# A change to a kernel

A Trainium2 kernel in Tile. Each change is traced through the code before it is run; then its result is given, and at the end why.

## The inputs

From the reference program:

~~~python
D_MODEL = 1024
BATCH = 1
SEQ = 512
DEPTH = 1
CTX_LEN = 256
GRID_W = 64
N_MOD = 6
ADA_SCALE = 0.5
LN_EPS = 1e-5
DN_ALPHA = (2 * DEPTH) ** 0.25
DN_BETA = (8 * DEPTH) ** -0.25
SSD_HEADS = 8
SSD_HEAD_DIM = 64
SSD_INNER = SSD_HEADS * SSD_HEAD_DIM
SSD_GROUPS = 2
SSD_STATE = 128
SSD_CONV = 3
SSD_CHUNK = 128
SSD_XBC = SSD_INNER + 2 * SSD_GROUPS * SSD_STATE
RWKV_HEADS = 4
RWKV_HEAD_DIM = 64
RWKV_WIDTH = RWKV_HEADS * RWKV_HEAD_DIM
RWKV_DECAY_LORA = 64
RWKV_ICLR_LORA = 64
RWKV_GATE_LORA = 128
RWKV_COLS = 3 * RWKV_WIDTH + 2 * RWKV_DECAY_LORA + 2 * RWKV_ICLR_LORA + RWKV_GATE_LORA
RWKV_LNX_EPS = 64e-5
GLA_HEADS = 4
GLA_KEY_DIM = 32
GLA_VAL_DIM = 64
GLA_K_WIDTH = GLA_HEADS * GLA_KEY_DIM
GLA_V_WIDTH = GLA_HEADS * GLA_VAL_DIM
GLA_GATE_LORA = 16
GLA_GATE_NORMALIZER = 16.0
GLA_CHUNK = 16
MIX_WIDTH = SSD_INNER + RWKV_WIDTH + GLA_V_WIDTH
N_EXPERTS = 64
TOP_K = 8
N_GROUPS = 8
TOPK_GROUPS = 4
EXPERT_DIM = 256
SHARED_DIM = 256
ROUTED_SCALE = 2.5
def setup_inputs(seed=0):
    out = dict(first_inputs(seed))
    for name, value in second_inputs(seed + 1).items():
        if name != "x":
            out[name + "_2"] = value
    return out
def setup_inputs(seed=0):
    import zlib
    import numpy as np
    out = dict(_drawn_inputs(seed))
    spreads = {}
    factors = {'ssd_conv_b': 3.512,
     'ssd_d': 3.195,
     'rwkv_w2': 3.695,
     'rwkv_a0': 6.4,
     'rwkv_kk': 2.67,
     'rwkv_lnx_w': 3.084,
     'rwkv_lnx_b': 4.662,
     'gla_norm_w': 2.88,
     'g_subln_2': 3.53,
     'g_ffn_2': 2.874,
     'g_final_2': 2.796}
    for name, (base, spread) in spreads.items():
        noise = np.random.default_rng([zlib.crc32(name.encode()), seed]).standard_normal(out[name].shape)
        drawn = base * np.exp(spread * noise) if base else spread * noise
        out[name] = jnp.asarray(drawn.astype(out[name].dtype))
    for name, factor in factors.items():
        out[name] = (out[name] * factor).astype(out[name].dtype)
    return out
~~~

## The kernel

This version passes the check below. Parts that the changes do not touch are left out, as marked.

~~~python
import math
from collections import deque
from contextlib import ExitStack
import numpy as np
import concourse.bacc as bacc
import concourse.bass as bass
import concourse.tile as tile
from concourse import mybir
from concourse._compat import with_exitstack
from concourse.bass_utils import run_bass_kernel_spmd
F32 = mybir.dt.float32
F32R = mybir.dt.float32r
# ... lines 13 to 16 left out
OP = mybir.AluOpType
# ... lines 18 to 20 left out
P = 128
D = 1024
KT = D // P
T = 512
TC = 256
TA = T + TC
NT = T // P
# ... lines 28 to 36 left out
class Kernel:
    def __init__(self, ctx, tc, I, out, dbg=None):
        self.ctx, self.tc, self.nc, self.I, self.out = ctx, tc, tc.nc, I, out
        self.dbg = dbg
        self.nacc = 4
    def dump(self, name, ap):
        if self.dbg is not None:
            self.dbg(self.nc, name, ap)
    def pool(self, name, bufs=1, space=None, ctx=None, side=None):
        kw = {"space": space} if space is not None else {}
        if side is not None:
            kw["side"] = side
        if space != DRAM:
            kw["reuse_waits"] = "tile"
        return (ctx or self.ctx).enter_context(self.tc.tile_pool(name=name, bufs=bufs, **kw))
    def acc(self, name):
        return self.ps.tile([P, 512], F32, tag="acc", name=name, bufs=self.nacc)
    def sm(self, name):
        return self.ps.tile([P, 512], F32, tag="sm", name=name, bufs=4)
    def split(self, h, l, src):
        nc = self.nc
        nc.scalar.copy(h, src)
        nc.vector.tensor_tensor(l, src, h.bitcast(F32), OP.subtract)
    def mm3(self, out, ah, al, bh, bl, start, stop):
        mm = self.nc.tensor.matmul
        mm(out, ah, bh, start=start, stop=False)
        mm(out, ah, bl, start=False, stop=False)
        mm(out, al, bh, start=False, stop=stop)
    def rstd(self, out, var, scale, eps):
        nc = self.nc
        p, n = var.shape[0], var.free_size()
        nc.vector.tensor_scalar(out, var, scale, eps, OP.mult, OP.add)
        nc.gpsimd.tensor_tensor(out, out, self.mhalf[:p, :n], OP.pow)
    def ln_stats(self, pool, x, eps, tag):
        nc = self.nc
        st = pool.tile([P, 2, 6], F32, tag=tag + "st", name=tag + "st")
        mv = pool.tile([P, 2], F32, tag=tag + "mv", name=tag + "mv")
        for g in range(2):
            nc.vector.bn_stats(st[:, g, :], x[:, g * 512:(g + 1) * 512])
        nc.vector.bn_aggr(mv, st)
        rs = pool.tile([P, 1], F32, tag=tag + "rs", name=tag + "rs")
        self.rstd(rs, mv[:, 1:2], 1.0, eps)
        return mv[:, 0:1], rs
    def consts(self):
        nc = self.nc
        cp = self.cp = self.pool("const")
        c = cp.tile([P, CONST_COLS], F32, name="cst")
        nc.sync.dma_start(c, self.I["consts"])
        o = 0
        for name, n in CONSTS:
            setattr(self, name, c[:, o:o + n])
            o += n
        self.identb = cp.tile([P, P], BF16, name="identb")
        nc.vector.tensor_copy(self.identb, self.ident)
        self.identr = cp.tile([P, P], F32R, name="identr")
        nc.vector.tensor_copy(self.identr, self.ident)
        self.cs = cp.tile([P, 2, 8], F32, name="cs")
        self.x = cp.tile([P, NT, D], F32, name="x")
    def mixer_consts(self, ctx):
        nc = self.nc
        cm = self.pool("mconst", ctx=ctx)
        self.pcol = cm.tile([P, NPC], F32, name="pcol")
        nc.sync.dma_start(self.pcol, self.I["pcol"])
        nc.scalar.activation(self.cs.rearrange("p a k -> p (a k)"), self.pcol[:, 0:16], AF.Silu)
        c = cm.tile([P, MCONST_COLS], F32, name="mcst")
        o = 0
        for name, n in MCONSTS:
            setattr(self, name, c[:, o:o + n])
            o += n
        self.mask64 = [self.mask_f, self.mask_b]
        self.prow = cm.tile([P, NPR], F32, name="prow")
        self.lev = cm.tile([P, 2, 2, P], mybir.dt.uint8, name="lev")
        self.sc1 = cm.tile([P, 2, 8], F32, name="sc1")
        self.sh1 = cm.tile([P, 2, 8], F32, name="sh1")
        def rest(pool):
            nc.sync.dma_start(c, self.I["mconsts"])
            nc.sync.dma_start(self.prow, self.I["prow"].to_broadcast([P, NPR]))
            lf = pool.tile([P, 2 * 2 * P], F32, name="levf", bufs=1)
            nc.sync.dma_start(lf, self.I["levels"])
            nc.gpsimd.tensor_copy(self.lev.rearrange("p a b c -> p (a b c)"), lf)
        return rest
    def ada_load(self, n, w):
# ... lines 119 to 125 stand in the diff
        nc = self.nc
        pm = self.acc(f"adap{n}")
        for k in range(KT):
            nc.tensor.matmul(pm[:rows], self.cs[:, :rows, k], wt[:, k, :], start=(k == 0), stop=(k == KT - 1))
# ... lines 130 to 138 stand in the diff
                nc.tensor.matmul(pc[:, j * 2:j * 2 + 2], m[:, j * P:(j + 1) * P], self.ident[:2, :2], start=True, stop=True)
            pv = pc[:, :8].rearrange("p (j r) -> p r j", r=2)
            ks = slice(n % 2 * 4, n % 2 * 4 + 4)
            if n < 2:
                nc.vector.tensor_copy(self.sh1[:, :, ks], pv)
            else:
                nc.vector.tensor_scalar(self.sc1[:, :, ks], pv, 1.0, None, OP.add)
    def ada_rest(self, chunks, w):
        nc = self.nc
        for n in chunks:
            m = self.ada_chunk(n, *self.ada_load(n, w), 1)
            which, half = n // 2, n % 2
            if which == 4:
                nc.vector.tensor_scalar(m, m, 1.0, None, OP.add)
            nc.sync.dma_start(self.mods[which - 2:which - 1, half * 512:half * 512 + 512], m)
    def make_u(self, rest, prep, each):
        nc, I = self.nc, self.I
        V, G = nc.vector, nc.gpsimd
        up = self.up
        self.uh = up.tile([P, KT, TA], F32R, name="uh")
        self.ul = up.tile([P, KT, TA], F32R, name="ul")
        with ExitStack() as cx:
            lp = self.pool("lnp", bufs=2, ctx=cx, side="right")
            l1 = self.pool("lnp1", ctx=cx, side="right")
# ... lines 163 to 201 stand in the diff
        n = sum(n for _, n in W_IN[i:i + 1])
        if pool:
            raw = pool.tile([P, KT * n], F32, name=name + "r", bufs=1)
        else:
            raw = self.x.rearrange("p a n -> p (a n)")[:, i % 2 * 1920:][:, :KT * n]
        nc.sync.dma_start(raw, self.I["w_in1_pack"][:, o:o + KT * n])
        h = self.wp.tile([P, KT, 272], F32R, tag="wh", name=name + "h")[:, :, :n]
        l = self.wp.tile([P, KT, 272], F32R, tag="wl", name=name + "l")[:, :, :n]
        self.split(h, l, raw.rearrange("p (k n) -> p k n", k=KT))
        return h, l
    def feat(self, w, j, n, name, x_only):
        h, l = w
        px = self.acc(name + "x")
        res = [px[:n, :T]]
        for k in range(KT):
            self.mm3(px[:n, :T], h[:, k, j:j + n], l[:, k, j:j + n], self.uh[:, k, TC:], self.ul[:, k, TC:],
                     k == 0, k == KT - 1)
        if not x_only:
            pc = self.acc(name + "c")
            for k in range(KT):
                self.mm3(pc[:n, :TC], h[:, k, j:j + n], l[:, k, j:j + n], self.uh[:, k, :TC], self.ul[:, k, :TC],
                         k == 0, k == KT - 1)
            res.append(pc[:n, :TC])
        return res
    def toks(self, w, j, n, t, name, out=None):
        h, l = w
        pm = self.acc(name)[:, :n] if out is None else out
        s = slice(t * P, (t + 1) * P)
        for k in range(KT):
            self.mm3(pm, self.uh[:, k, s], self.ul[:, k, s], h[:, k, j:j + n], l[:, k, j:j + n], k == 0, k == KT - 1)
        return pm
    def project(self, cx, cs, rest):
        nc, I = self.nc, self.I
        mx = self.mx
        pc = self.pcol
        self.omx = mx.tile([P, 9], F32, name="omx")
        self.omc = mx.tile([P, 9], F32, name="omc")
        mu = [pc[:, PC["mu"] + s * 9:PC["mu"] + s * 9 + 9] for s in range(4)]
        self.mu = mu
        nc.vector.tensor_tensor(self.omc, mu[0], mu[1], OP.add)
        nc.vector.tensor_tensor(self.omx, mu[2], mu[3], OP.add)
        nc.vector.tensor_tensor(self.omx, self.omx, self.omc, OP.add)
        for o in (self.omc, self.omx):
            nc.vector.tensor_scalar(o, o, -1.0, 1.0, OP.mult, OP.add)
        self.kT = mx.tile([P, 2, TA], F32, name="kT")
        self.rT = mx.tile([P, 2, T], F32, name="rT")
        self.twT = mx.tile([P, TA], F32, name="twT")
# ... lines 249 to 256 stand in the diff
            (h, l), ps = first
            for m in range(2):
                j = slice(m * P, m * P + P)
                for pm, ts in zip(ps[m], (slice(TC, TA), slice(0, TC))):
                    self.mm3(pm[:, :ts.stop - ts.start], h[:, k, j], l[:, k, j], self.uh[:, k, ts], self.ul[:, k, ts], k == 0, k == KT - 1)
        self.make_u(rest, prep, each)
        ms = self.ms = self.pool("ms", ctx=cs, side="right")
        for m in range(2):
            self.shift(self.kT[:, m], [first[1][m][0], first[1][m][1][:, :TC]], 2 + m)
        w = self.wgran(1, "wwd")
        self.shift(self.twT, self.feat(w, 0, P, "pwd", False), 6)
        nc.scalar.activation(self.twT, self.twT, AF.Tanh)
        self.shift(self.adT, self.feat(w, P, P, "pad", False), 7)
        with ExitStack() as cx:
            vp = self.pool("vp", ctx=cx)
            w = self.wgran(2, "wv")
            vT = vp.tile([P, 2, TA], F32, name="vT")
            for m in range(2):
                self.shift(vT[:, m], self.feat(w, m * P, P, f"pv{m}", False), 4 + m)
            self.to_tok(self.v_tok, [vT[:, 0], vT[:, 1]], NTA)
        w = self.wgran(3, "wr")
        for m in range(2):
            self.shift(self.rT[:, m], self.feat(w, m * P, P, f"pr{m}", True), m)
        self.gdr = mx.tile([P, T], F32, name="gdr")
        self.gqT = ms.tile([P, T], F32, name="gqT")
        w = self.wgran(4, "wgd")
        self.shift(self.gdr, self.feat(w, 0, P, "pgd", True), 8)
        nc.scalar.activation(self.gdr, self.gdr, AF.Tanh, scale=0.5)
        nc.vector.tensor_scalar(self.gdr, self.gdr, 0.5, 0.5, OP.mult, OP.add)
        p = self.feat(w, P, P, "pgq", True)
        nc.scalar.activation(self.gqT, p[0], AF.Copy, scale=32 ** -0.5)
        self.xs_tok = ms.tile([P, NTA, 512], F32, name="xs_tok")
        self.b_tok = ms.tile([P, NTA, 256], F32, name="b_tok")
        self.bmT = ms.tile([P, 2, TA], F32, name="bmT")
        self.cmT = ms.tile([P, 2, T], F32, name="cmT")
        with ExitStack() as cx:
            xp = self.pool("xp", bufs=2, ctx=cx)
            for g in range(4):
                w = self.wgran(5 + g, f"wx{g}")
                xsT = None
                for m in range(2):
                    j = g * 2 + m
                    if g < 2:
                        if m == 0:
                            xsT = xp.tile([P, 2, TA], F32, tag="xsT", name=f"xsT{g}", bufs=1)
                        dst = xsT[:, m]
                    else:
                        dst = self.bmT[:, m] if g == 2 else self.cmT[:, m]
                    self.conv(xp, dst, self.feat(w, m * P, P, f"px{j}", g == 3), j)
                if g < 2:
                    self.to_tok(self.xs_tok[:, :, g * 256:g * 256 + 256], [xsT[:, 0], xsT[:, 1]], NTA)
                elif g == 2:
                    self.to_tok(self.b_tok, [self.bmT[:, 0], self.bmT[:, 1]], NTA)
        self.dtt = ms.tile([P, NTA, 16], F32, name="dtt")
        self.zs = ms.tile([P, NT, 512], F32, name="zs")
        self.gv = ms.tile([P, NTA, 256], F32, name="gv")
        self.ogs = ms.tile([P, NT, 256], F32, name="ogs")
        self.gkT = ms.tile([P, TA], F32, name="gkT")
        self.gdT = ms.tile([32, TA], F32, name="gdT")
        w = self.wgran(9, "wgv")
        for t in range(NTA):
            p = self.toks(w, 0, 272, t, f"pgv{t}")
            nc.scalar.copy(self.gv[:, t], p[:, :256])
            nc.vector.tensor_tensor(self.dtt[:, t], p[:, 256:272], self.prow[:, PR["dt_bias"]:PR["dt_bias"] + 16], OP.add)
        w = self.wgran(10, "wgk")
        p = self.feat(w, 0, P, "pgk", False)
        nc.scalar.copy(self.gkT[:, TC:], p[0])
        nc.scalar.copy(self.gkT[:, :TC], p[1])
        p = self.feat(w, P, 32, "pgdd", False)
        nc.scalar.copy(self.gdT[:, TC:], p[0])
        nc.scalar.copy(self.gdT[:, :TC], p[1])
        for g in range(2):
            w = self.wgran(11 + g, f"wz{g}")
            for t in range(NT):
                nc.scalar.activation(self.zs[:, t, g * 256:g * 256 + 256], self.toks(w, 0, 256, t + 2, f"pz{g}{t}"), AF.Silu)
        w = self.wgran(13, "wog")
        for t in range(NT):
            nc.scalar.activation(self.ogs[:, t], self.toks(w, 0, 256, t + 2, f"pog{t}"), AF.Silu)
    def shift(self, dst, p, j):
        nc = self.nc
# ... lines 337 to 340 left out
        nc.scalar.activation(dx, x, AF.Copy, scale=self.omx[:, j:j + 1])
# ... lines 342 to 346 left out
        if len(p) > 1:
            c, dc = p[1], dst[:, :TC]
            nc.scalar.activation(dc, c, AF.Copy, scale=self.omc[:, j:j + 1])
            stt(dc[:, 1:], c[:, :TC - 1], m[0], dc[:, 1:], OP.mult, OP.add)
            stt(dc[:, :TC - 1], c[:, 1:], m[1], dc[:, :TC - 1], OP.mult, OP.add)
    def conv(self, pool, dst, p, j):
# ... lines 353 to 357 left out
        for (x, o, n) in ((p[0], TC, T), (p[1], 0, TC)) if both else ((p[0], TC, T),):
            y = dst[:, o:o + n] if both else dst
            nc.scalar.activation(y, x, AF.Identity, bias=b, scale=w[1])
# ... lines 361 to 363 left out
    def to_tok(self, dst, feats, n):
        nc = self.nc
        for t in range(0, n, 2):
            pt = self.sm("tt")
            for a in range(2):
                for m in range(2):
                    nc.tensor.transpose(pt[:, (a * 2 + m) * P:(a * 2 + m + 1) * P],
                                        feats[m][:, (t + a) * P:(t + a + 1) * P], self.ident)
            nc.vector.tensor_copy(dst[:, t:t + 2, :], pt.rearrange("p (a c) -> p a c", a=2))
    def ssd(self):
        nc = self.nc
        V, G = nc.vector, nc.gpsimd
        FWD, BWD = [0, 1, 2, 3, 4, 5], [1, 0, 5, 4, 3, 2]
        with ExitStack() as cx:
# ... lines 378 to 382 left out
            nc.scalar.activation(tmp, tmp, AF.Exp, scale=-1.0)
            nc.scalar.activation(tmp, tmp, AF.Ln, bias=1.0)
# ... lines 385 to 388 left out
            pa = self.sm("acs")
# ... lines 390 to 393 left out
            pb = self.sm("tot")
# ... lines 395 to 398 left out
            V.tensor_tensor(dend, tot, acs, OP.subtract)
# ... lines 400 to 403 left out
            for d, order in ((0, FWD), (1, BWD)):
                prev = None
                for n, t in enumerate(order):
# ... lines 407 to 412 left out
                    ph = self.sm(f"st{d}{t}")
# ... lines 414 to 418 left out
                    if prev is None:
                        nc.scalar.copy(H, p3)
# ... lines 421 to 424 left out
            for t in range(2, NTA):
                xt = t - 2
                ts_, xs_ = slice(t * P, (t + 1) * P), slice(xt * P, (xt + 1) * P)
                pcb = self.sm(f"cb{t}")[:, :256].rearrange("p (g l) -> p g l", g=2)
                for g in range(2):
                    nc.tensor.matmul(pcb[:, g], self.bmT[:, g, ts_], self.cmT[:, g, xs_], start=True, stop=True)
                sc, xdt = [], []
                for d, tri in ((0, self.triu), (1, self.tril)):
# ... lines 433 to 438 left out
                    S = s2.tile([P, 8, P], F32, tag=f"sc{d}", name=f"sc{d}{t}")
                    for g in range(2):
                        pl = self.sm(f"seg{t}{d}{g}").rearrange("p (h l) -> p h l", l=P)
# ... lines 442 to 445 left out
                        V.tensor_tensor(Sg, pl, bc(acs[:, t, d * 8 + g * 4:d * 8 + g * 4 + 4], P), OP.subtract)
# ... lines 447 to 449 left out
                    sc.append(S)
                py = self.sm(f"y{t}").rearrange("p (h v) -> p h v", v=64)
                for h in range(8):
                    for d in range(2):
                        nc.tensor.matmul(py[:, h], sc[d][:, h], xdt[d][:, h], start=(d == 0), stop=(d == 1))
# ... lines 455 to 458 left out
                for d in range(2):
                    po = self.sm(f"yo{t}{d}")
# ... lines 461 to 485 left out
    def cums(self, pool, src, d, tag):
        nc = self.nc
        L = pool.tile([P, TA], F32, tag=tag + "L", name=tag + "L")
        E = pool.tile([P, TA], F32, tag=tag + "E", name=tag + "E")
# ... lines 490 to 493 left out
        if d == 0:
            nc.gpsimd.tensor_tensor(E, L, src, OP.subtract)
        else:
            E3 = E.rearrange("p (c t) -> p c t", t=64)
            nc.gpsimd.tensor_tensor(E3, bc(tot, 64), L3, OP.subtract)
            nc.gpsimd.tensor_tensor(L, E, src, OP.add)
        return L, E, tot
    def gla(self):
        nc = self.nc
        V, G = nc.vector, nc.gpsimd
        FWD, BWD = [0, 1, 2, 3, 4, 5], [1, 0, 5, 4, 3, 2]
        with ExitStack() as cx:
# ... lines 506 to 517 left out
            for d, order in ((0, FWD), (1, BWD)):
# ... lines 519 to 521 left out
                for o, n in ((0, TC), (TC, T)):
                    pg = self.sm(f"pg{d}{o}")[:, :n]
# ... lines 524 to 526 left out
                nc.scalar.activation(ab, ab, AF.Exp, scale=-1.0)
                nc.scalar.activation(ab, ab, AF.Ln, bias=1.0)
                V.scalar_tensor_tensor(g, g, 0.0, ab, OP.min, OP.subtract)
# ... lines 530 to 532 left out
                nc.scalar.activation(dc, tot, AF.Exp, scale=1 / 16.0)
# ... lines 534 to 538 left out
                V.tensor_tensor(a3, L3, bc(mid, 64), OP.subtract)
# ... lines 540 to 543 left out
                nc.scalar.activation(ex[:, TC:], arg[:, TC:], AF.Exp, scale=-1 / 16.0)
                V.tensor_tensor(kc, ex[:, TC:], self.gkT[:, TC:], OP.mult)
                nc.scalar.activation(qx, arg[:, TC:], AF.Exp, scale=1 / 16.0)
                V.tensor_tensor(qx, qx, self.gqT, OP.mult)
                qq = gp.tile([P, T], F32, tag=f"qq{d}", name=f"qq{d}")
                nc.scalar.activation(qq, L[:, TC:], AF.Exp, scale=1 / 16.0)
                V.tensor_tensor(qq, qq, self.gqT, OP.mult)
                ke = gp.tile([P, TA], F32, tag="gt", bufs=4, name=f"gke{d}")
                V.tensor_tensor(ke.rearrange("p (c t) -> p c t", t=64), bc(tot, 64), L3, OP.subtract)
                nc.scalar.activation(ke, ke, AF.Exp, scale=1 / 16.0)
# ... lines 554 to 556 left out
                for t in order:
                    pt = self.sm(f"gkt{d}{t}")[:, :P]
                    nc.tensor.transpose(pt, ke[:, t * P:(t + 1) * P], self.ident)
                    kt = g2.tile([P, P], F32, tag="gkt", name=f"gkts{d}{t}")
                    nc.scalar.copy(kt, pt)
                    st = g2.tile([P, 2, 256], F32, tag="gst", name=f"gsts{d}{t}")
                    for c in ((0, 1) if d == 0 else (1, 0)):
                        ps = self.sm(f"gst{d}{t}{c}")[:, :256]
# ... lines 565 to 574 left out
            for t in range(2, NTA):
                xt = t - 2
                po = self.sm(f"go{t}")[:, :256].rearrange("p (h v) -> p h v", v=64)
                sc = []
                for d in range(2):
# ... lines 580 to 583 left out
                    pl = self.sm(f"gsc{t}{d}").rearrange("p (h i) -> p h i", i=P)
# ... lines 585 to 587 left out
                    sc.append(S)
                for h in range(4):
                    for d in range(2):
                        nc.tensor.matmul(po[:, h], sc[d][:, h], self.gv[:, t, h * 64:h * 64 + 64], start=(d == 0), stop=(d == 1))
                pi = self.sm(f"gi{t}")[:, :256]
# ... lines 593 to 597 left out
                nc.scalar.copy(o, pi)
# ... lines 599 to 602 left out
    def rwkv(self):
        nc, I = self.nc, self.I
        V, G = nc.vector, nc.gpsimd
        ORDER = ([0, 1, 2, 3, 4, 5], [1, 0, 5, 4, 3, 2])
        pc = self.pcol
        with ExitStack() as cx:
# ... lines 609 to 622 left out
            for d in range(2):
                z = {k: rp.tile(sh, F32, name=f"{k}{d}") for k, sh in
# ... lines 625 to 630 left out
            for m in range(2):
# ... lines 632 to 635 left out
                for o, n in ((0, TC), (TC, T)):
                    pn = self.sm(f"nrm{m}{o}")[:, :n]
# ... lines 638 to 653 left out
            for d in range(2):
                for j in range(2):
                    nc.sync.dma_start(self.rows(self.tsc[d][j]), self.rz[d]["GG"].rearrange("p a b i -> p (a b) i"))
# ... lines 657 to 670 left out
    def rwkv_first(self, d, t, n):
        nc = self.nc
        V, G = nc.vector, nc.gpsimd
# ... lines 674 to 678 left out
        for X, O, sg_ in ((Q, QA, -1.0), (K, KA, 1.0)):
# ... lines 680 to 687 left out
            if sg_ < 0:
                nc.sync.dma_start(self.rows(self.nsc[d][n % 2]), QA[:, 0])
# ... lines 690 to 695 left out
    def rows(scr):
# ... lines 697 to 700 left out
        V, G = nc.vector, nc.gpsimd
# ... lines 702 to 715 left out
    def rwkv_prep(self, d, t):
        nc = self.nc
        V, G = nc.vector, nc.gpsimd
# ... lines 719 to 723 left out
        sh = [P, 2, P]
        tile_ = lambda tag, bufs=None: r2.tile(sh, F32, tag=f"{tag}{d}", name=f"{tag}{d}{t}", **({"bufs": bufs} if bufs else {}))
# ... lines 726 to 731 left out
        for w in range(2):
            for m in range(2):
                j = w * 4 + d * 2 + m
                nc.scalar.activation(sa[:, w, m], pw[:, w, m], AF.Tanh, bias=self.bh[:, j:j + 1], scale=0.5)
# ... lines 736 to 739 left out
        L, E = tile_("L", 1), tile_("E", 1)
# ... lines 741 to 743 left out
        if d == 0:
            G.tensor_tensor(E, L, sg, OP.subtract)
        else:
            G.tensor_tensor(ch(E), bc(tot, 64), ch(L), OP.subtract)
            G.tensor_tensor(L, E, sg, OP.add)
        dC = r2.tile([P, 2, 2], F32, tag=f"dC{d}", name=f"dC{d}{t}", bufs=3)
        nc.scalar.activation(dC, tot, AF.Exp, scale=-EC)
        ex = tile_("ex", 1)
        nc.scalar.activation(ex, L, AF.Exp, scale=EC)
# ... lines 753 to 769 left out
        nc.scalar.activation(E, E, AF.Exp, scale=-EC)
        V.tensor_tensor(Pf, E, self.kk[:, :, ts_], OP.mult)
        if isx:
            nc.scalar.activation(L, L, AF.Exp, scale=-EC)
            V.tensor_tensor(Rf, L, self.rT[:, :, xs_], OP.mult)
        return Q, K, PR, dC
    def rps(self, d, name):
        return self.acc(name) if d else self.sm(name)
    def rwkv_step(self, d, t, n, ready, S):
        nc = self.nc
        V, G = nc.vector, nc.gpsimd
# ... lines 781 to 783 left out
        ps = lambda name: self.rps(d, f"{name}{d}{t}")
# ... lines 785 to 788 left out
        new = lambda tag, sh, bufs=1: r2.tile(sh, F32, tag=f"{tag}{d}", name=f"{tag}{d}{t}", bufs=bufs)
# ... lines 790 to 793 left out
        nc.sync.dma_start(Vt, self.rows(self.tsc[d][n % 2]))
        pt = heads(ps("T0"))
        for h in range(4):
            nc.tensor.transpose(pt[:, h], Vt[:, h], self.ident)
        nc.scalar.copy(Tm, pt)
        for l in range(4, 6):
# ... lines 800 to 803 left out
            nc.scalar.copy(W, pw)
# ... lines 805 to 824 left out
        for m in range(2):
            for a_ in range(2):
                nc.tensor.transpose(p1[:, a_, m], qk[:, a_, m], self.ident)
            nc.tensor.transpose(p2[:, m], Pf[:, m], self.ident)
        hv = lambda ap: ap.rearrange("p m (h k) -> p (m h) k", h=2)
        nc.scalar.copy(PZ[:, :, 0], hv(p2))
        nc.scalar.copy(qt, hv(p1[:, 0]))
        nc.scalar.copy(kt, hv(p1[:, 1]))
# ... lines 833 to 836 left out
        nc.scalar.copy(PZ[:, :, 1], pz)
# ... lines 838 to 841 left out
        nc.scalar.copy(XZ.rearrange("p h a k -> p h (a k)"), px)
        pmg = [ps(f"pm{c}").rearrange("p (a m k) -> p a m k", a=4, m=2) for c in range(2)]
        for h in range(2):
            hs = slice(h * 64, h * 64 + 64)
            for m in range(2):
                j = 2 * m + h
                for c in range(2):
                    cs = slice(c * 64, c * 64 + 64)
                    pm, pg = pmg[c][hs, 0, m], pmg[c][hs, 1, m]
                    nc.tensor.matmul(pm, XZ[cs, j, 0], qt[cs, j], start=True, stop=True)
                    nc.tensor.matmul(pg, kt[cs, j], v4[cs, j], start=True, stop=False)
                    nc.tensor.matmul(pg, qt[cs, j], XZ[cs, j, 1], start=False, stop=True)
            for c in range(2):
                nc.scalar.copy(MT[hs, :, c, hs], pmg[c][hs, 0])
                nc.scalar.copy(GG[hs, :, c, hs], pmg[c][hs, 1])
        if isx:
            py = ps("py")[:, :256].rearrange("p (m i) -> p m i", m=2)
# ... lines 859 to 872 left out
            else:
                nc.scalar.copy(ya, p0f)
# ... lines 875 to 890 left out
    def rwkv_out(self, xt, y, ks, g2w, r2):
        nc = self.nc
        V, G = nc.vector, nc.gpsimd
        self.dump(f"yr{xt}", y)
        xs_ = slice(xt * P, (xt + 1) * P)
        pg = self.sm(f"gate{xt}")[:, :256]
# ... lines 897 to 901 left out
        pb = self.sm(f"bonp{xt}")[:, :4]
# ... lines 903 to 914 left out
        for h in range(4):
            V.tensor_scalar(y4[:, h], y4[:, h], mv[:, h, 0:1], rs[:, h:h + 1], OP.subtract, OP.mult)
# ... lines 917 to 922 left out
    def transpose_split(self, h, l, srcs):
# ... lines 924 to 927 left out
        for k0 in range(0, KT, per):
            pt = self.sm("tsp")
            for k in range(k0, k0 + per):
                for j, x in enumerate(srcs):
                    nc.tensor.transpose(pt[:, (k - k0) * w + j * P:(k - k0) * w + (j + 1) * P], x[:, k * P:(k + 1) * P], self.ident)
            pv = pt[:, :per * w].rearrange("p (k t) -> p k t", k=per)
# ... lines 934 to 938 left out
    def normalize(self, pool, dst, src, tag):
        V = self.nc.vector
# ... lines 941 to 943 left out
        self.nc.scalar.activation(dst, src, AF.Identity, bias=nb, scale=rs)
# ... lines 945 to 954 left out
    def load(self, src, name):
        raw = self.granule("r", F32, src.shape[-1], name)
        self.nc.sync.dma_start(raw, src)
        return raw, name
    def parts(self, loaded):
        raw, name = loaded
# ... lines 961 to 963 left out
    def gran(self, src, name):
        return self.parts(self.load(src, name))
    def mix_out(self, cx, shared, begin):
        nc, I = self.nc, self.I
        V, G = nc.vector, nc.gpsimd
# ... lines 969 to 971 left out
        load = lambda g: self.load(I["w_out1_pack"][:, g * 2048:(g + 1) * 2048], f"wo{g}")
        w = [load(0), load(1)]
        yT = [[hp.tile([P, KT, P], F32R, tag=f"T{i}{t}", name=f"y{i}{t}") for i in range(2)] for t in range(NT)]
        for t in range(NT):
            self.transpose_split(yT[t][0], yT[t][1], [self.ymix[:, t]])
            w[t] = self.parts(w[t])
            if t < 2:
                w.append(load(t + 2))
# ... lines 980 to 991 left out
        def out(t, *gs_):
            for g in gs_:
                gs = slice(g * 256, g * 256 + 256)
                pm = self.acc(f"wo{g}{t}")[:, :256]
                for k in range(KT):
                    c = slice(k * 256, k * 256 + 256)
                    self.mm3(pm, yT[t][0][:, k], yT[t][1][:, k], w[g][0][:, c], w[g][1][:, c], k == 0, k == KT - 1)
                tm = r2.tile([P, 256], F32, tag="mt", name=f"mt{g}{t}")
                V.tensor_tensor(tm, pm, g1b[:, gs], OP.mult)
# ... lines 1001 to 1012 left out
        def turn(t):
            self.hT[t] = [hp.tile([P, KT, P], F32R, tag=f"T{i}{t}", name=f"h{i}{t}") for i in range(2)]
            self.transpose_split(self.hT[t][0], self.hT[t][1], [hs[t]])
            self.route(t, r2, rb, rh, rl)
# ... lines 1017 to 1023 left out
        turn(0)
        norm(1)
        out(3, 1, 2, 3)
        turn(1)
        norm(2)
        shared(0)
        turn(2)
        norm(3)
        shared(1)
        turn(3)
# ... lines 1034 to 1036 left out
    def route(self, t, r2, rb, rh, rl):
        V = self.nc.vector
        E = 64
        pm = self.sm(f"rt{t}")[:, :E]
        for k in range(KT):
            self.mm3(pm, self.hT[t][0][:, k], self.hT[t][1][:, k], rh[:, k], rl[:, k], k == 0, k == KT - 1)
        s = r2.tile([P, E], F32, tag="s", name=f"s{t}")
        sel = r2.tile([P, E], F32, tag="sel", name=f"sel{t}")
        self.nc.scalar.activation(s, pm, AF.Sigmoid)
# ... lines 1046 to 1067 left out
        pp = self.sm(f"pl{t}")[:, :E]
# ... lines 1069 to 1073 left out
        sm = r2.tile([P, 1], F32, tag="sm", name=f"sum{t}")
        V.tensor_tensor(wts, s, mask, OP.mult)
        V.tensor_reduce(sm, wts, AX.X, OP.add)
        V.reciprocal(sm, sm)
        V.tensor_scalar(wts, wts, sm, 2.5, OP.mult, OP.mult)
        for i in range(1, 4):
            part = self.tok[:, t, :, i]
            V.tensor_copy(part, wts)
            if i < 3:
                V.tensor_tensor(wts, wts, part, OP.subtract)
    def select(self, pool, dst, wt, places, toks, name):
        nc = self.nc
        ps = self.sm(name)[:, :4]
# ... lines 1087 to 1095 left out
    def hidden(self, name, gr, ep, xh, xl):
        nc = self.nc
        pg = self.acc(name + "gu")
# ... lines 1099 to 1105 left out
    def down(self, name, g2, ep, hid, put):
        nc = self.nc
        h2, l2 = [g.rearrange("p (k n) -> p k n", k=2) for g in g2]
        pt = self.sm(name + "ht")[:, :256].rearrange("p (k t) -> p k t", k=2)
        for k in range(2):
            nc.tensor.transpose(pt[:, k], hid[:, k * P:(k + 1) * P], self.ident)
        th = ep.tile([P, 2, P], F32R, tag="th", name=name + "th")
        tl = ep.tile([P, 2, P], F32R, tag="tl", name=name + "tl")
        self.split(th, tl, pt)
        for half in range(2):
            py = self.acc(name + f"y{half}")
# ... lines 1117 to 1120 left out
    def moe(self):
        nc, I = self.nc, self.I
        V, G = nc.vector, nc.gpsimd
        E, NJ = 64, 3
        self.hrows = self.dram.tile([T, D], F32, name="hrows")
        self.yrows = self.dram.tile([T, D], F32, name="yrows")
        with ExitStack() as cx:
# ... lines 1128 to 1138 left out
            with ExitStack() as c2:
                self.grans(self.pool("ew", ctx=c2), 2, 5)
                es = self.pool("es", bufs=2, ctx=c2)
# ... lines 1142 to 1162 left out
                def putter(name, end, scale=None):
                    yo = []
                    def put(half, py):
# ... lines 1166 to 1168 left out
                        if scale is None:
                            nc.scalar.copy(o, py)
                        else:
                            nc.scalar.activation(o, py, AF.Copy, scale=scale)
# ... lines 1173 to 1176 left out
                with ExitStack() as c3:
                    sh = []
                    def shared(t):
                        if t is None:
                            w = src(I["sh_pack"])
                            sh.extend(self.gran(w[i], f"shg{i}") for i in range(2))
                            sh.append(self.load(w[2], "shg2"))
                            return
                        if t == 0:
                            sh[2] = self.parts(sh[2])
                        job(f"sh{t}", sh, self.hT[t],
                            putter(f"sh{t}", lambda y: nc.sync.dma_start(self.yrows[t * P:(t + 1) * P, :], y)))
                    self.mix_out(c3, shared, begin)
                self.grans(self.pool("ew2", ctx=c2), 4, 0, False)
                ep = self.ep = self.pool("ea", bufs=2, ctx=c2)
# ... lines 1192 to 1221 left out
    def select_job(self, pool, dst, wt, oe, ob, name):
        V = self.nc.vector
        E = 64
# ... lines 1225 to 1240 left out
        nc, I = self.nc, self.I
        V, G = nc.vector, nc.gpsimd
# ... lines 1243 to 1258 left out
    def overflow_lists(self, rp, nj):
        nc = self.nc
        V = nc.vector
        NO = 32
        pc = self.sm("cnt")[:, :64]
# ... lines 1264 to 1279 left out
        V.tensor_tensor(self.ob, self.iota[:, :NO], self.ob, OP.subtract)
        V.tensor_scalar(self.ob, self.ob, 1.0, None, OP.add)
    def overflow(self, sp, j0):
        nc, I = self.nc, self.I
        V, G = nc.vector, nc.gpsimd
# ... lines 1285 to 1287 left out
        with self.tc.For_i(0, n):
            with ExitStack() as cx:
# ... lines 1290 to 1314 left out
                def put(half, py):
                    nc.scalar.activation(yo[:, half * 512:half * 512 + 512], py, AF.Copy, scale=wt)
# ... lines 1317 to 1324 left out
    def norm_T(self, pool, gcol, name, jt, pt_):
        nc = self.nc
        V = nc.vector
        h = pool.tile([P, KT, T], F32R, tag="uh", name=name + "h")
        l = pool.tile([P, KT, T], F32R, tag="ul", name=name + "l")
        def tile_(t):
# ... lines 1331 to 1338 left out
            V.tensor_scalar(dg, self.ident, ss[:, :1], None, OP.mult)
            for k0 in range(0, KT, 4):
                pt = self.pst(*pt_, f"{name}p{t}{k0}").rearrange("p (k t) -> p k t", k=4)
                for k in range(4):
                    nc.tensor.matmul(pt[:, k], self.x[:, t, (k0 + k) * P:(k0 + k + 1) * P], dg, start=True, stop=True)
                for k in range(4):
                    g = gcol[:, k0 + k:k0 + k + 1]
                    hv, lv = h[:, k0 + k, ts_], l[:, k0 + k, ts_]
                    nc.scalar.activation(hv, pt[:, k], AF.Copy, scale=g)
                    V.scalar_tensor_tensor(lv, pt[:, k], g, hv.bitcast(F32), OP.mult, OP.subtract)
        return h, l, tile_
    def rope(self, dst, src, cs, sn, heads, half):
        V = self.nc.vector
# ... lines 1352 to 1355 left out
        sh = [P, heads, half]
        for a in range(2):
            V.tensor_tensor(t[:, :, a], s4[:, :, 1 - a], sn[:, a].unsqueeze(1).to_broadcast(sh), OP.mult)
            V.tensor_tensor(d4[:, :, a], s4[:, :, a], cs.unsqueeze(1).to_broadcast(sh), OP.mult)
# ... lines 1360 to 1362 left out
    def block2(self, start):
        nc, I = self.nc, self.I
        with ExitStack() as cx:
# ... lines 1366 to 1371 left out
            norm = lambda l: self.norm_T(self.u, cols[:, l * 16:l * 16 + 8], f"nm{l}", ("po", 1), ("acc", 3))
# ... lines 1373 to 1375 left out
            for l in range(2):
                with ExitStack() as c2:
                    mh, ml = self.mixer2(l, c2, *nm[:2])
                with ExitStack() as c2:
                    up = self.pool(f"uf{l}", ctx=c2)
                    nf = self.norm_T(up, cols[:, l * 16 + 8:l * 16 + 16], f"nf{l}", ("lg", 2), ("pt", 2))
                    self.out2(l, mh, ml, nf[2])
                    self.dump(f"xm{l}", self.x)
                    if l == 0:
                        nm = norm(1)
                        self.ffn(l, c2, *nf[:2], nm[2])
                    else:
                        self.ffn(l, c2, *nf[:2], self.final(c2))
                self.dump(f"xf{l}", self.x)
    def pst(self, tag, bufs, name):
        return self.ps.tile([P, 512], F32, tag=tag, name=name, bufs=bufs)
    def mixer2(self, l, cx, uh, ul):
        nc, I = self.nc, self.I
        V, G = nc.vector, nc.gpsimd
        at = self.pool(f"at{l}", ctx=cx)
# ... lines 1396 to 1418 left out
        V.tensor_tensor(nlam, lm[:, 1:2], lm[:, 0:1], OP.subtract)
        V.tensor_scalar(nlam, nlam, lam_init, None, OP.subtract)
# ... lines 1421 to 1428 left out
        def indexer():
            w = self.wx if l == 0 else self.idx_weights(l)
            for t in range(NT):
                ts_ = slice(t * P, (t + 1) * P)
                pm = self.acc(f"pi{t}")[:, :296]
                for k in range(KT):
                    c = slice(k % 4 * 296, k % 4 * 296 + 296)
                    self.mm3(pm, uh[:, k, ts_], ul[:, k, ts_], w[k // 4][0][:, c], w[k // 4][1][:, c], k == 0, k == KT - 1)
                r = w2.tile([P, 288], F32, tag="ri", name=f"ri{t}")
                self.rope(r, pm[:, :288], csi[:, t], sni[:, t], 9, 16)
                nc.scalar.activation(iw[:, t], pm[:, 288:296], AF.Copy, scale=1 / 16.0)
                st = w2.tile([P, 9, 3, 32], F32R, tag="rs", name=f"rs{t}", bufs=1)
                r3 = r.rearrange("p (h d) -> p h d", h=9)
                nc.scalar.copy(st[:, :, 0], r3)
                V.tensor_tensor(st[:, :8, 1], r3[:, :8], st[:, :8, 0].bitcast(F32), OP.subtract)
                G.tensor_copy(st[:, :8, 2], st[:, :8, 0])
                G.tensor_copy(st[:, 8, 1], st[:, 8, 0])
                V.tensor_tensor(st[:, 8, 2], r3[:, 8], st[:, 8, 0].bitcast(F32), OP.subtract)
                def turn(t=t, st=st, ts_=ts_):
                    for j0, n in ((0, 4), (4, 4), (8, 1)):
                        pt = self.pst("pt", 2, "iT").bitcast(F32R)[:96, :n * P].rearrange("p (m q) -> p m q", m=n)
                        for m in range(n):
                            nc.tensor.transpose(pt[:, m], st[:, j0 + m].rearrange("p a d -> p (a d)"), self.identr)
                        if n == 4:
                            nc.scalar.copy(iqT[:, j0:j0 + 4, ts_], pt)
                        else:
                            nc.scalar.copy(ikT[:, ts_], pt[:, 0])
                catch_up()
                late.append(turn)
        def project(what, half):
# ... lines 1459 to 1461 left out
            for t in range(NT):
                ts_ = slice(t * P, (t + 1) * P)
                pm = self.acc(f"pj{what}{t}")[:, :256]
                for k in range(KT):
                    c = slice(k * 256, k * 256 + 256)
                    self.mm3(pm, uh[:, k, ts_], ul[:, k, ts_], wh[:, c], wl[:, c], k == 0, k == KT - 1)
                if what[0] == "v":
                    nc.scalar.copy(dst[:, t, half * 256:half * 256 + 256], pm)
# ... lines 1470 to 1472 left out
                self.rope(r, pm, cs[:, t], sn[:, t], 4, 32)
                def turn(r=r, ts_=ts_):
                    pt = self.pst("pt", 2, "hT")[:, :256].rearrange("p (m q) -> p m q", m=2)
                    for m in range(2):
                        nc.tensor.transpose(pt[:, m], r[:, m * P:(m + 1) * P], self.ident)
                    nc.scalar.copy(dst[:, half * 2:half * 2 + 2, ts_], pt)
                catch_up()
                late.append(turn)
        Mb = [None] * NT
        sc = [None] * NT
        def score(b):
            n = (b + 1) * P
            bs = slice(b * P, (b + 1) * P)
            sc[b] = s = at.tile([P, T], F32, tag="sc", bufs=3, name=f"sc{b}")[:, :n]
# ... lines 1487 to 1497 left out
        def rounds(b, r0, r1):
            s = sc[b]
# ... lines 1500 to 1520 left out
        def pv(out, p, v, c0, w, b):
            n = b + 1
            pt = self.pst("pt", 2, "pT")[:, :n * P].rearrange("p (s q) -> p s q", s=n)
            for s in range(n):
                nc.tensor.transpose(pt[:, s], p[:, s * P:(s + 1) * P], self.ident)
            st = w2.tile([P, NT, P], F32, tag="pTs", name="pTs")[:, :n]
            nc.scalar.copy(st, pt)
            for s in range(n):
                nc.tensor.matmul(out, st[:, s], v[:, s, c0:c0 + w], start=(s == 0), stop=(s == n - 1))
        def attend(b):
            po = self.pst("po", 1, f"oA{b}").rearrange("p (h d) -> p h d", h=8)
            rA = w2.tile([P, 8], F32, tag="rA", name=f"rA{b}")
            for h in range(8):
                pl, lg, mxv = logits(qA, kA, b, h, f"lA{b}{h}", Mb[b])
                nc.scalar.activation(lg, pl, AF.Exp, bias=mxv, scale=0.125, accum_out=rA[:, h:h + 1])
# ... lines 1536 to 1538 left out
        def differ(b, mh, ml):
            bs = slice(b * P, (b + 1) * P)
            po = self.pst("po", 1, f"oB{b}").rearrange("p (h d) -> p h d", h=4)
            for h in range(4):
                ps_ = []
                rB = w2.tile([P, 2], F32, tag="rB", name=f"rB{b}{h}")
                for c in range(2):
                    pl, lg, mxv = logits(qB, kB, b, 2 * h + c, f"lB{b}{h}{c}")
                    nc.scalar.activation(lg, pl, AF.Exp, bias=mxv, scale=0.125, accum_out=rB[:, c:c + 1])
# ... lines 1548 to 1561 left out
            for k0, src in ((0, mixA[:, b]), (4, ob)):
                pt = self.pst("pt", 2, "mT").rearrange("p (k t) -> p k t", k=4)
                for k in range(4):
                    nc.tensor.transpose(pt[:, k], src[:, k * P:(k + 1) * P], self.ident)
                self.split(mh[:, k0:k0 + 4, bs], ml[:, k0:k0 + 4, bs], pt)
# ... lines 1567 to 1596 left out
        mh = self.u.tile([P, KT, T], F32R, tag="uh", name=f"mh{l}")
        ml = self.u.tile([P, KT, T], F32R, tag="ul", name=f"ml{l}")
# ... lines 1599 to 1603 left out
    def out2(self, l, mh, ml, done):
        w = [None] * 4
        for g, t in [(g, t) for g in (0, 1) for t in range(NT)] + [(g, t) for t in range(NT) for g in (2, 3)]:
# ... lines 1607 to 1610 left out
            pm = self.acc(f"wo{t}")[:, :256]
            for k in range(KT):
                c = slice(k * 256, k * 256 + 256)
                self.mm3(pm, mh[:, k, ts_], ml[:, k, ts_], w[g][0][:, c], w[g][1][:, c], k == 0, k == KT - 1)
            self.nc.vector.tensor_tensor(self.x[:, t, gs_], self.x[:, t, gs_], pm, OP.add)
            if g == 3:
                done(t)
    def ffn(self, l, cx, uh, ul, done):
        nc, I = self.nc, self.I
        V = nc.vector
# ... lines 1621 to 1623 left out
        for grp in range(2):
# ... lines 1625 to 1627 left out
            for f in range(0, NF, 2):
# ... lines 1629 to 1632 left out
                for j in range(nf):
                    ps = []
                    for nm, (wh, wl) in (("g", wg), ("u", wu)):
                        pm = self.acc(f"ff{nm}")
                        for hs in (slice(0, 256), slice(256, 512)) if grp + f == 0 else (slice(0, T),):
                            for k in range(KT):
                                c = slice((j * 8 + k) * P, (j * 8 + k + 1) * P)
                                self.mm3(pm[:, hs], wh[:, c], wl[:, c], uh[:, k, hs], ul[:, k, hs], k == 0, k == KT - 1)
                        ps.append(pm)
# ... lines 1642 to 1645 left out
            for half in range(2):
                hs_ = slice(half * 512, half * 512 + 512)
                pd = [self.pst(tag, bufs, f"dn{t}") for t, (tag, bufs) in enumerate((("lg", 2), ("lg", 2), ("pt", 2), ("pt", 2)))]
# ... lines 1649 to 1671 left out
        nc, I = self.nc, self.I
# ... lines 1673 to 1680 left out
    def mixer(self, c1):
        rest = self.mixer_consts(c1)
        self.mx = self.pool("mx", ctx=c1)
        with ExitStack() as cs:
# ... lines 1685 to 1687 left out
            with ExitStack() as cx:
                aw = self.pool("adaw2", ctx=cx)
                self.mods = self.dram.tile([4, D], F32, name="mods")
                self.ssd()
                self.ada_rest(range(4, 8), aw)
                self.gla()
                self.ada_rest(range(8, 12), aw)
# ... lines 1695 to 1708 left out
W_IN = [([(o, n) for o, n in c], sum(n for _, n in c)) for c in
# ... lines 1710 to 1723 left out
CONSTS = [("ident", P), ("ones", P), ("mhalf", 32), ("lowrow", P), ("negrow", 64), ("triu", P), ("iota", P), ("iota1", P), ("iotap", 1),
          ("tokf", NT), ("endf", P + 4)]
MCONSTS = [("tril", P), ("blk1", P), ("mask_f", 256), ("mask_b", 256), ("reset", TA), ("hmask", 256), ("eye16", 256)]
CONST_COLS = sum(n for _, n in CONSTS)
MCONST_COLS = sum(n for _, n in MCONSTS)
def const_arrays():
    i = np.arange(P)
    r, q = i[:, None], i[None, :]
    same = r // 64 == q // 64
    full = lambda v, n: np.broadcast_to(v, (P, n))
    v = {"ident": r == q, "ones": full(1.0, P), "mhalf": full(-0.5, 32), "lowrow": full(q < 64, P), "negrow": full(NEG, 64),
# ... lines 1735 to 1739 left out
    return [np.concatenate([np.asarray(v[k], np.float32) for k, _ in g], axis=1) for g in (CONSTS, MCONSTS)]
# ... lines 1741 to 1751 left out
def pack(inputs):
# ... lines 1753 to 1756 left out
    rows = {"dt_bias": g["ssd_dt_bias"], "a_log": g["ssd_a_log"], "ssd_d": g["ssd_d"], "ssd_norm": g["ssd_norm_w"],
            "lnx_w": g["rwkv_lnx_w"], "lnx_b": g["rwkv_lnx_b"], "gla_norm": g["gla_norm_w"]}
    pcol = np.concatenate([cols[k] for k, _ in PCOLS], axis=1)
    prow = np.concatenate([rows[k].reshape(1, -1) for k, _ in PROWS], axis=1)
# ... lines 1761 to 1791 left out
def layout(d):
# ... lines 1793 to 1799 left out
    a["w_in1_pack"] = np.ascontiguousarray(np.concatenate([cols(cs) for cs, _ in W_IN], axis=1))
# ... lines 1801 to 1805 left out
def kernel(**inputs):
    d = {k: np.asarray(v) for k, v in inputs.items()}
    nc = bacc.Bacc("TRN2", target_bir_lowering=False, num_devices=1)
    arrays, I = {}, {}
    for name, a in layout(d).items():
        arrays[f"in_{name}_dram"] = a
        I[name] = nc.dram_tensor(f"in_{name}_dram", a.shape, mybir.dt.from_np(a.dtype), kind="ExternalInput").ap()
# ... lines 1813 to 1817 left out
~~~

## The check

Each version is built for the chip and then run in the instruction-level simulator with its race detector on. The run must end, and the outputs must be finite and agree with the reference within bounds. A version can fail by a data race, a semaphore race, a deadlock, NaN or inf, wrong values, a read of memory that it has not written, or a refusal by the build. The simulator fills memory that was never written with NaN and refuses most reads of bytes that still belong to an earlier tile. Tile gives a tile its slot at its first write; tiles of one tag take their slots in the order in which the code first writes them, while other ready work may be reordered; a deadlock over slots is found when the kernel is built.

## Change 1, to the kernel above

~~~diff
--- before.py
+++ after.py
@@ -119,7 +119,7 @@
         nc = self.nc
         wt = w.tile([P, KT, 512], F32, tag="w", name=f"adaw{n}")
         nc.sync.dma_start(wt, self.I["ada_w"][0].rearrange("(k p) n -> p k n", p=P)[:, :, n * 512:(n + 1) * 512])
-        m = w.tile([2, 512], F32, tag="m", name=f"adam{n}", bufs=1)
+        m = w.tile([2, 512], F32, tag="m", name=f"adam{n}")
         nc.sync.dma_start(m, self.I["ada_b"][:, n * 512:(n + 1) * 512].to_broadcast([2, 512]))
         return wt, m
     def ada_chunk(self, n, wt, m, rows):
@@ -130,9 +130,9 @@
         m = m[:rows]
         nc.vector.tensor_tensor(m, m, pm[:rows], OP.add)
         return m
-    def ada_first(self, loaded):
-        nc = self.nc
-        for n in (0, 2, 1, 3):
+    def ada_first(self, loaded, chunks):
+        nc = self.nc
+        for n in chunks:
             m = self.ada_chunk(n, *loaded[n], 2)
             pc = self.sm(f"adac{n}")
             for j in range(4):
@@ -163,39 +163,41 @@
             lns = [l1.tile([P, D], F32, name=f"lny{t}") for t in range(2)] + [self.x[:, t] for t in range(NT)]
             ada = {}
             with ExitStack() as c2:
-                aw = self.pool("adaw", bufs=4, ctx=c2)
+                aw = self.pool("adaw", bufs=2, ctx=c2)
                 def load(*ts):
                     for t in ts:
                         src = I["ctx"][0, t * P:(t + 1) * P, :] if t < 2 else I["x"][0, (t - 2) * P:(t - 1) * P, :]
                         nc.sync.dma_start(lns[t], src)
                 ada[0] = self.ada_load(0, aw)
                 ada[2] = self.ada_load(2, aw)
-                load(2, 3, 4, 5)
+                load(2, 3, 4, 5, 0, 1)
+                prep(lp)
                 ada[1] = self.ada_load(1, aw)
                 ada[3] = self.ada_load(3, aw)
-                load(0, 1)
                 for t in (2, 3, 4, 5, 0, 1):
                     mu, rs = self.ln_stats(lp, lns[t], LN_EPS, "ln")
                     V.tensor_scalar(lns[t], lns[t], mu, rs, OP.subtract, OP.mult)
-                self.ada_first(ada)
-            prep(lp)
+                def turn(k):
+                    for (t0, n, r) in ((2, 4, 0), (0, 2, 1)):
+                        pt = self.sm(f"ut{k}_{t0}")
+                        for j in range(n):
+                            nc.tensor.transpose(pt[:, j * P:(j + 1) * P], lns[t0 + j][:, k * P:(k + 1) * P], self.ident)
+                        w = n * P
+                        uf = lp.tile([P, 512], F32, tag="uf", name=f"uf{k}_{t0}", bufs=4)[:, :w]
+                        sc, sh = self.sc1[:, r, k:k + 1], self.sh1[:, r, k:k + 1]
+                        if n == 4:
+                            V.tensor_scalar(uf, pt[:, :w], sc, sh, OP.mult, OP.add)
+                        else:
+                            nc.scalar.activation(uf, pt[:, :w], AF.Identity, bias=sh, scale=sc)
+                        h, l = self.uh[:, k, t0 * P:t0 * P + w], self.ul[:, k, t0 * P:t0 * P + w]
+                        nc.scalar.copy(h, uf)
+                        (G if n == 2 else V).tensor_tensor(l, uf, h.bitcast(F32), OP.subtract)
+                    each(k)
+                for c in range(2):
+                    self.ada_first(ada, (c, c + 2))
+                    for k in range(4 * c, 4 * c + 4):
+                        turn(k)
             rest(lp)
-            for k in range(KT):
-                for (t0, n, r) in ((2, 4, 0), (0, 2, 1)):
-                    pt = self.sm(f"ut{k}_{t0}")
-                    for j in range(n):
-                        nc.tensor.transpose(pt[:, j * P:(j + 1) * P], lns[t0 + j][:, k * P:(k + 1) * P], self.ident)
-                    w = n * P
-                    uf = lp.tile([P, 512], F32, tag="uf", name=f"uf{k}_{t0}", bufs=4)[:, :w]
-                    sc, sh = self.sc1[:, r, k:k + 1], self.sh1[:, r, k:k + 1]
-                    if n == 4:
-                        V.tensor_scalar(uf, pt[:, :w], sc, sh, OP.mult, OP.add)
-                    else:
-                        nc.scalar.activation(uf, pt[:, :w], AF.Identity, bias=sh, scale=sc)
-                    h, l = self.uh[:, k, t0 * P:t0 * P + w], self.ul[:, k, t0 * P:t0 * P + w]
-                    nc.scalar.copy(h, uf)
-                    (G if n == 2 else V).tensor_tensor(l, uf, h.bitcast(F32), OP.subtract)
-                each(k)
     def wgran(self, i, name, pool=None):
         nc = self.nc
         o = sum(n for _, n in W_IN[:i]) * KT
@@ -249,8 +251,8 @@
         self.adT = mx.tile([P, TA], F32, name="adT")
         self.v_tok = mx.tile([P, NTA, 256], F32, name="v_tok")
         first = []
+        self.wp = self.pool("wp", bufs=2, ctx=cx)
         def prep(pool):
-            self.wp = self.pool("wp", bufs=2, ctx=cx)
             first.append(self.wgran(0, "wk", pool))
             first.append([(self.acc(f"pk{m}x"), self.acc(f"pk{m}c")) for m in range(2)])
         def each(k):
~~~

### Trace

1. The diff, hunk by hunk.
   - `ada_load`: tile `m` loses `bufs=1`, so tag `m` takes the pool's count.
   - `ada_first`: takes `chunks` in place of the fixed (0, 2, 1, 3). It uses PSUM tags `acc` (`adap{n}`) and `sm` (`adac{n}`), and writes `sh1`/`sc1`.
   - `make_u`: `adaw` goes from 4 to 2 buffers. The ctx loads and `prep(lp)` move forward, before chunks 1 and 3 are loaded.
   - `make_u`: the transpose loop becomes `turn(k)`, run inside the `adaw` scope in two halves. Each half follows `ada_first(ada, (c, c + 2))`. `rest(lp)` moves to the end.
   - `project`: pool `wp` opens before `make_u` rather than in `prep`.

2. Tag `m` and tag `w` with two slots. The first writes are in the order 0, 2, 1, 3. Question: can the DMA of `adaw1` block something that chunk 0 needs?
   - `adaw1` takes the slot of `adaw0`, which is free once the eight matmuls of `adap0` have read it.
   - Those matmuls need `wt` 0 and `cs`. The `m` 0 row is needed by the add that follows. Both DMAs stand earlier on the sync queue than `adaw1`.
   - The token loads and the `wk` load of `prep` also stand earlier.
   - `adam1` waits for `adam0`, whose last readers are the small matmuls into `adac0`. Besides the `m` 0 row after its add, these need only an `sm` slot and `ident`.
   - No cycle here: everything that frees the slots stands ahead of the waiting DMA.

3. Which columns each half supplies. `ks = slice(n % 2 * 4, n % 2 * 4 + 4)`.
   - Chunks 0 and 2 are even: `sh1[:, :, 0:4]` comes from n=0 and `sc1[:, :, 0:4]` from n=2.
   - Chunks 1 and 3 give columns 4 to 7.
   - With c=0 the turns are k=0..3 and read columns 0..3. With c=1 they are k=4..7 and read columns 4..7.
   - The middle trip k=3 reads `sc1[:, r, 3:4]`, written by chunk 2; the last, k=7, reads column 7, written by chunk 3. Each column has its writer before its reader, so the values are right if the program can run.

4. `rest(lp)` at the end. It loads `mcst`, `prow` and `lev`. The turns use `ident` (from `consts`), `sc1`, `sh1`, `lns`, `uh` and `ul`. The printed `each` uses only `wk`, `uh`, `ul` and `first`. None reads a constant that `rest` loads, so the move leaves no unwritten read there.

5. SBUF space at the new overlap.
   - `adaw` was 4 × 16384 + 2048 = 67584 bytes per partition; it is now 2 × 16384 + 2 × 2048 = 36864.
   - `wp` is 2 × 2 × 8 × 272 × 4 = 34816 and now lives beside `adaw`.
   - Together that is 71680, a growth of 4096 over the old `adaw` peak.
   - The Trainium skill gives about 208 KiB usable per partition. The widths of `pcol` and `prow`, and the pools opened in lines 1685 to 1687, are left out, so the total cannot be formed and no refusal follows from the printed lines.

6. PSUM tag `acc`. The tile is `[P, 512]` F32, that is 2048 bytes, one bank. `bufs=self.nacc` with `self.nacc = 4`, beside `sm` with 4: 4 + 4 = 8 banks. The Trainium skill's PSUM page gives 8 banks per partition, so these two tags fill PSUM and a fifth `acc` slot cannot stand beside four `sm` slots.

7. Who holds the `acc` slots. `prep` makes `pk0x`, `pk0c`, `pk1x` and `pk1c`, but a slot is given only at the first write, so the early `prep` call alone takes none. The first writes in code order are now:
   - `ada_first(ada, (0, 2))`: `adap0`, `adap2` (two slots).
   - `turn(0)` then `each(0)`: `pk0x`, `pk0c`, `pk1x`, `pk1c` (four slots).
   - `turn(1)`..`turn(3)`: accumulate into the same four.
   - `ada_first(ada, (1, 3))`: `adap1`, `adap3`.

   In the old order all four `adap` tiles were written before the first `pk` write.

8. First trips by hand. `adap0` takes slot 0 and `adap2` slot 1. Each is released after `nc.vector.tensor_tensor(m, m, pm[:rows], OP.add)`. `pk0x` and `pk0c` take slots 2 and 3, and `pk1x` and `pk1c` take slots 0 and 1 after the adds. After `each(0)` all four slots belong to `pk` tiles.

9. Question: is any `pk` slot free before `adap1` is written? The accumulation is `self.mm3(pm[:, :ts.stop - ts.start], ..., k == 0, k == KT - 1)`, over k=0..7 into the same tiles. Their readers come after `make_u` returns: `self.shift(self.kT[:, m], [first[1][m][0], first[1][m][1][:, :TC]], 2 + m)`. The release therefore waits for the matmuls of k=7 and then for `shift`.

10. What k=4 needs. `each(4)` reads `self.uh[:, 4, ts]`. That is written by `nc.scalar.copy(h, uf)`, where `uf` uses `sc1[:, r, 4:5]` and `sh1[:, r, 4:5]`. Those are written from `adac3` and `adac1`, which read the sums of `adap3` and `adap1`. The chain is a ring:
    - `adap1` waits for a slot held by a `pk` tile.
    - The `pk` tile is released after k=7 and its `shift`.
    - k=4..7 wait for `sc1`/`sh1` columns 4..7.
    - Those columns wait for `adap1` and `adap3`.

11. Question: can reordering of ready work break the ring? Writing `adap1` and `adap3` ahead of `pk0x` would, but tiles of one tag are first written in code order, and `pk0x` comes first. A larger `nacc` set in an unseen line would exceed eight banks beside `sm` by step 6. The ring stands on every schedule.

12. Other new neighbours. `sm` tiles `ut{k}_{t0}` and `adac{n}` are released by evacuations that need no `acc` slot, so they add no second ring. The operands in `turn` keep their engines: PSUM is read by VectorE and ScalarE, and GpSimd reads only SBUF tiles `uf` and `h`.

13. Weighing. The space growth of step 5 is undecided but modest. The `acc` ring of steps 7 to 11 is certain: four accumulators stay open across the point where two more tiles of their tag must be written, and those tiles feed the second half of the same accumulations. The forecast is a deadlock over slots, found when the kernel is built.

Verdict before the run: it deadlocks (chance of passing: 3 in 100).

### Result

The version deadlocked.

~~~text
DeadlockException: Deadlock detected!
Tile adap1_346 (needed by I-347, InstMatmult from kernel.py::129) is waiting for a slot of tag 'acc' of pool 'ps' (bufs=4); all of that tag's slots are held by pk0c_137, pk0x_136, pk1c_139, pk1x_138.
If the tiles on a line above must be live at the same time, raise bufs= for their tag or give some of them another tag.
  line 1816, in kernel: with tile.TileContext(nc) as tc:
~~~

## Trying a fix

Steps 7 to 11 found this fault: the message's `adap1`, written by the matmul of line 129, waits on tag `acc` (bufs=4), whose holders `pk0x`, `pk0c`, `pk1x` and `pk1c` wait for columns that `adap1` supplies. One repair is another tag: with `adap{n}` there, `sm` tiles empty without `acc`.

~~~diff
--- before.py
+++ after.py
@@ -125,5 +125,5 @@
     def ada_chunk(self, n, wt, m, rows):
         nc = self.nc
-        pm = self.acc(f"adap{n}")
+        pm = self.sm(f"adap{n}")
         for k in range(KT):
             nc.tensor.matmul(pm[:rows], self.cs[:, :rows, k], wt[:, k, :], start=(k == 0), stop=(k == KT - 1))
~~~

With `adap{n}` in `sm`, the four `pk` tiles alone hold `acc` until `shift`. Each `adap` waits at most for earlier `ut` or `adac` tiles, whose readers need no later `sm` tile, so no ring forms. PSUM stays at 4 + 4 banks and SBUF is unchanged. `ada_rest` also moves to `sm`, between `ssd` and `gla`, with short-lived tiles. The left-out callers and a fault hidden behind the deadlock remain the risk. Chance of passing: 88 in 100.

The patched version passed the check.

The pass confirms that the patch cures the fault and that space suffices; the patched version was not run on a chip. It gives up `acc` for every `adap` tile, in `ada_rest` too, where no ring was shown. The forecast's "at most for earlier `ut` or `adac` tiles" is false there: `adap` tiles follow `ssd` tiles, `gla` tiles or one another. Its "between `ssd` and `gla`" omits the call after `gla`.

## Why change 1 failed

One tag shares its `bufs` slots, and a slot is held until its tile's last reader; tiles of a tag are first written in code order. The message names the four `pk` tiles as holders, the code shows their reads in `shift` still to come, and the check's text gives the order of first writes. Before the change, `self.ada_first(ada)` ran all four chunks ahead of the first `each(k)`, so no `adap` tile had to wait for a `pk` tile's slot.

On a chip. The build stops while the instructions are being ordered, so no program exists and nothing reaches a chip.

The trace in hindsight. Steps 7 to 10 decided it, and the result confirms the waiter, the holders and the count.

The last sentence of step 2 is wrong as worded: the matmuls that free the slots of `adaw0` and `adam0` are written in `ada_first`, after the `adaw1` DMA. What stands ahead of that DMA is the loads those matmuls need, and that is enough for its finding of no cycle.

Step 5 rested on left-out pools and stayed open; the patched version, which has the same pools, built and passed, so space was no obstacle. Step 12's claim that `sm` forms no second ring fits that pass too, with the `adap` tiles added to the tag. Its reason, that the evacuations need no `acc` slot, is true only of the evacuating instructions themselves: for k=4 to 7 they read columns 4 to 7, which in change 1 wait for `adap1` and `adap3` and so for `acc` slots. The finding still holds, because those `ut` tiles are first written after `adac1` and `adac3` and so cannot hold an `sm` slot that these need.

To carry over. When a change moves a tile's first write to a place where earlier tiles of its tag are still in use, count the slots that those tiles hold. If they hold all of them, check whether what remains before the last use of each depends on the moved tile; the build deadlocks on this tag if none of them can be released without it.
